# A change to a kernel

A Trainium2 kernel in Tile. Each change is traced through the code before it is run; then its result is given, and at the end why.

## The inputs

From the reference program:

~~~python
D_MODEL = 2048
BATCH = 1
SEQ = 256
DEPTH = 1
POOL_WIDTH = D_MODEL // 2
POOL_WINDOWS = (2, 4, 8, 16)
N_POOL_GROUPS = len(POOL_WINDOWS)
POOL_GROUP = POOL_WIDTH // N_POOL_GROUPS
N_Q_HEADS = 16
N_KV_HEADS = 4
GROUP = N_Q_HEADS // N_KV_HEADS
HEAD_DIM = D_MODEL // N_Q_HEADS
NSA_WIDTH = N_Q_HEADS * HEAD_DIM
KV_WIDTH = N_KV_HEADS * HEAD_DIM
CMP_BLOCK = 32
CMP_STRIDE = 16
CMP_HIDDEN = 2 * HEAD_DIM
SEL_BLOCK = 64
N_SEL = 16
WINDOW = 512
Q_BLOCK = 128
ROPE_THETA = 10000.0
EPS = 1e-6
NEG = -1e30
FORCE = 1e6
N_BRANCHES = 2
IN_SPLITS = (POOL_WIDTH, POOL_WIDTH, NSA_WIDTH, KV_WIDTH, KV_WIDTH, KV_WIDTH, KV_WIDTH,
             KV_WIDTH, KV_WIDTH, NSA_WIDTH, 3 * N_Q_HEADS)
D_IN = sum(IN_SPLITS)
kernel_name = "hybrid_pool_nsa_gated_block"
_drawn_inputs = setup_inputs
def setup_inputs(seed: int = 0) -> dict:
    key = jax.random.key(seed)
    ks = jax.random.split(key, 20)
    f32 = jnp.float32
    nrm = lambda k, shape, fan: jax.random.normal(k, shape, f32) * (fan ** -0.5)
    L = DEPTH
    return {
        "x": jax.random.normal(ks[0], (BATCH, SEQ, D_MODEL), f32),
        "norm_w": 1.0 + 0.05 * jax.random.normal(ks[1], (L, D_MODEL), f32),
        "w_in": nrm(ks[2], (L, D_MODEL, D_IN), D_MODEL),
        "pool_mix": nrm(ks[3], (L, N_POOL_GROUPS, POOL_GROUP, POOL_GROUP), POOL_GROUP),
        "pool_scale": 1.0 + 0.1 * jax.random.normal(ks[4], (L, POOL_WIDTH), f32),
        "cmp_pe_k": 0.1 * jax.random.normal(ks[5], (L, CMP_BLOCK, HEAD_DIM), f32),
        "cmp_w1_k": nrm(ks[6], (L, CMP_BLOCK, HEAD_DIM, CMP_HIDDEN), CMP_BLOCK * HEAD_DIM),
        "cmp_w2_k": nrm(ks[7], (L, CMP_HIDDEN, HEAD_DIM), CMP_HIDDEN),
        "cmp_pe_v": 0.1 * jax.random.normal(ks[8], (L, CMP_BLOCK, HEAD_DIM), f32),
        "cmp_w1_v": nrm(ks[9], (L, CMP_BLOCK, HEAD_DIM, CMP_HIDDEN), CMP_BLOCK * HEAD_DIM),
        "cmp_w2_v": nrm(ks[10], (L, CMP_HIDDEN, HEAD_DIM), CMP_HIDDEN),
        "w_pool_out": nrm(ks[11], (L, POOL_WIDTH, D_MODEL), POOL_WIDTH),
        "w_nsa_out": nrm(ks[12], (L, NSA_WIDTH, D_MODEL), NSA_WIDTH),
        "w_merge": nrm(ks[13], (L, D_MODEL, N_BRANCHES * D_MODEL), D_MODEL),
        "b_merge": 0.01 * jax.random.normal(ks[14], (L, N_BRANCHES * D_MODEL), f32),
        "w_out": nrm(ks[15], (L, D_MODEL, D_MODEL), D_MODEL),
        "final_norm_w": 1.0 + 0.05 * jax.random.normal(ks[16], (D_MODEL,), f32),
    }
def setup_inputs(seed=0):
    import zlib
    import numpy as np
    out = dict(_drawn_inputs(seed))
    spreads = {}
    factors = {'cmp_pe_k': 8.0,
     'cmp_w1_k': 3.357,
     'cmp_w2_k': 3.213,
     'cmp_pe_v': 7.552,
     'b_merge': 47.565}
    for name, (base, spread) in spreads.items():
        noise = np.random.default_rng([zlib.crc32(name.encode()), seed]).standard_normal(out[name].shape)
        drawn = base * np.exp(spread * noise) if base else spread * noise
        out[name] = __import__('jax').numpy.asarray(drawn.astype(out[name].dtype))
    for name, factor in factors.items():
        out[name] = (out[name] * factor).astype(out[name].dtype)
    return out
~~~

## The kernel

This version passes the check below.

~~~python
import math
from collections import deque
import numpy as np
import concourse.bass as bass
import concourse.bacc as bacc
import concourse.tile as tile
from concourse import mybir
from concourse.bass_utils import run_bass_kernel_spmd
F32 = mybir.dt.float32
F32R = mybir.dt.float32r
BF16 = mybir.dt.bfloat16
AF = mybir.ActivationFunctionType
OP = mybir.AluOpType
AX = mybir.AxisListType
PSUM = bass.MemoryType.PSUM
D = 2048
S = 256
KT = D // 128
PW = 1024
NQ, NKV, GRP, HD = 16, 4, 4, 128
KVW = NKV * HD
CB, CS, CH = 32, 16, 256
NCMP = (S - CB) // CS + 1
WINDOWS = (2, 4, 8, 16)
EPS = 1e-6
NEG = -1e30
SCALE = HD ** -0.5
NBR = 3 * NQ
U0 = 0
GP0 = U0 + PW
Q0 = GP0 + PW
KC0 = Q0 + D
VC0 = KC0 + KVW
KS0 = VC0 + KVW
VS0 = KS0 + KVW
KW0 = VS0 + KVW
VW0 = KW0 + KVW
GN0 = VW0 + KVW
GB0 = GN0 + D
PCOLS = list(range(U0, U0 + PW)) + list(range(GP0, GP0 + PW)) + list(range(GB0, GB0 + NBR))
PCH = [(0, 420), (420, 840), (840, 1260), (1260, 1680), (1680, 2096)]
CONST = {}
_off = 0
for _n, _w in (("ident", 128), ("m0", 272), ("m1", 272), ("cos", 128), ("sin", 256), ("inval", 1),
               ("pair", 2), ("ccos", 64), ("csin", 128), ("psc", 8), ("pek", 32), ("pev", 32),
               ("w2k", 256), ("w2v", 256)):
    CONST[_n] = (_off, _off + _w)
    _off += _w
NCONST = _off + (_off % 2)
NB = 1056
def tables():
    half = HD // 2
    inv = (10000.0 ** (-np.arange(half, dtype=np.float64) / half)).astype(np.float32)
    def rot(pos):
        ang = (pos.astype(np.float32)[:, None] * inv[None, :]).astype(np.float64)
        return np.cos(ang).astype(np.float32), np.sin(ang).astype(np.float32)
    t = {}
    t["ident"] = np.eye(128, dtype=np.float32)
    q = np.arange(128)
    causal = np.where(q[None, :] <= q[:, None], 0.0, NEG).astype(np.float32)
    n = np.arange(16)
    end = n * CS + CB - 1
    cm = [np.where((end[None, :] <= (i * 128 + q)[:, None]) & (n < NCMP)[None, :], 0.0, NEG).astype(np.float32)
          for i in range(2)]
    t["m0"] = np.concatenate([cm[0], causal, causal], 1)
    t["m1"] = np.concatenate([cm[1], np.zeros((128, 256), np.float32)], 1)
    c, s = rot(np.arange(S))
    t["cos"] = np.concatenate([c[:128], c[128:]], 1)
    t["sin"] = np.concatenate([-s[:128], s[:128], -s[128:], s[128:]], 1)
    t["inval"] = (q < CB - 1).astype(np.float32)[:, None]
    rows = np.arange(128)
    g = (rows % 32) // 16
    t["pair"] = np.stack([g == 0, g == 1], 1).astype(np.float32)
    c, s = rot(np.arange(NCMP) * CS + CB - 1)
    c, s = np.repeat(c, NKV, 0), np.repeat(s, NKV, 0)
    pad = np.zeros((128 - NCMP * NKV, half), np.float32)
    t["ccos"] = np.concatenate([c, pad], 0)
    t["csin"] = np.concatenate([np.concatenate([-s, s], 1), np.concatenate([pad, pad], 1)], 0)
    tt = np.arange(S)
    band = np.zeros((128, 4, 384), np.float32)
    icnt = np.zeros((4, S), np.float32)
    for gi, w in enumerate(WINDOWS):
        cnt = np.minimum(tt + 1, w).astype(np.float32)
        m = ((tt[:, None] <= tt[None, :]) & (tt[:, None] > tt[None, :] - w)).astype(np.float32)
        m -= np.diag(cnt)
        band[:, gi, :256] = m[:128]
        band[:, gi, 256:] = m[128:, 128:]
        icnt[gi] = 1.0 / cnt
    t["band"] = band.reshape(128, 1536)
    t["icnt"] = np.ascontiguousarray(np.broadcast_to(icnt.reshape(1, 1024), (128, 1024)))
    return t
class Unit:
    def __init__(self, n, mm=None, pre=None, post=None):
        self.n, self.mm, self.pre, self.post = n, mm, pre, post
        self.off = 0
def units_of(kind, i):
    if kind == "mix":
        return 2
    return 4 if kind == "po" else 8
def chunk(kind, i=0):
    return [(kind, i, j) for j in range(units_of(kind, i))]
def plan():
    seq = []
    for two in zip(chunk("p", 0), chunk("p", 1)):
        seq += two
    for c in (("p", 2), ("mix", 0), ("p", 3), ("p", 4), ("kc", 0), ("vc", 0)):
        seq += chunk(*c)
    for w, pair in (("w1k", ("ks", "kw")), ("w1v", ("vs", "vw"))):
        big = chunk(pair[0]) + chunk(pair[1])
        for j, u in enumerate(chunk(w)):
            seq += big[2 * j:2 * j + 2] + [u]
    for i in range(4):
        for kind in ("q", "gn", "m", "po"):
            seq += chunk(kind, i)
    for c in (("m", 4), ("m", 5), ("no", 0), ("no", 1), ("m", 6), ("no", 2), ("m", 7), ("no", 3)):
        seq += chunk(*c)
    for i in range(4):
        seq += chunk("wo", i)
    return seq
KVCOL = {"kc": KC0, "vc": VC0, "ks": KS0, "kw": KW0, "vs": VS0, "vw": VW0}
def columns(kind, i):
    if kind == "p":
        return PCOLS[PCH[i][0]:PCH[i][1]]
    if kind in KVCOL:
        return slice(KVCOL[kind], KVCOL[kind] + KVW)
    if kind == "q":
        return slice(Q0 + i * 512, Q0 + i * 512 + 512)
    if kind == "gn":
        return slice(GN0 + i * 512, GN0 + i * 512 + 512)
    return slice(i * 512, i * 512 + 512)
def width(kind, i):
    return PCH[i][1] - PCH[i][0] if kind == "p" else 512
SOURCE = {"m": "w_merge", "po": "w_pool_out", "no": "w_nsa_out", "wo": "w_out"}
def pack_weights(a):
    packed = {}
    for kind, i, j in plan():
        if j:
            continue
        if kind == "mix":
            m = a["pool_mix"].reshape(4, 2, 128, 256).transpose(2, 0, 1, 3).reshape(128, 2, 1024)
            w = m.transpose(1, 0, 2)
        elif kind in ("w1k", "w1v"):
            w = a["cmp_w1_k" if kind == "w1k" else "cmp_w1_v"].reshape(2, 8, 2, 128, CH).transpose(1, 3, 2, 0, 4)
        else:
            w = a[SOURCE.get(kind, "w_in")]
            w = w.reshape(w.shape[-2], w.shape[-1])[:, columns(kind, i)]
            w = w.reshape(w.shape[0] // 256, 2, 128, -1).transpose(0, 2, 1, 3)
        packed[kind, i] = np.ascontiguousarray(w).reshape(w.shape[0], -1)
    return np.concatenate([packed[kind, i][j] for kind, i, j in plan()])
def body(nc, tc, d, out):
    wts, xT, xn, cst, bic, nwt, bmr, fnw = (d[k] for k in ("wts", "xT", "xn", "cst", "bic", "nwt", "bmr", "fnw"))
    sb = tc.alloc_tile_pool(name="sb", bufs=1)
    cp = tc.alloc_tile_pool(name="cp", bufs=1)
    pp = tc.alloc_tile_pool(name="pp", bufs=1, space=PSUM)
    dp = tc.alloc_tile_pool(name="dp", bufs=1, space=bass.MemoryType.DRAM)
    def blk(dt, name):
        return sb.tile([128, NB], dt, tag="B", bufs=NBLK, name=name)
    def half(dt, name):
        return sb.tile([128, 512], dt, tag="H", bufs=NHALF, name=name)
    def small(cols, name, bufs=4):
        return sb.tile([128, cols], F32, tag=f"s{cols}", bufs=bufs, name=name)
    def psum(tag, name):
        return pp.tile([128, 512], F32, tag=tag, bufs={"P": 4, "S": 2, "T": 2}[tag], name=name)
    mm, act, dve, pool = nc.tensor.matmul, nc.scalar.activation, nc.vector, nc.gpsimd
    def split(hi, lo, src, scale=None, eng=None):
        if scale is None:
            act(hi, src, AF.Copy)
            (eng or dve).tensor_tensor(lo, src, hi.bitcast(F32), op=OP.subtract)
        else:
            act(hi, src, AF.Copy, scale=scale)
            dve.scalar_tensor_tensor(lo, src, scale, hi.bitcast(F32), op0=OP.mult, op1=OP.subtract)
    def split4(parts, srcs):
        for (hi, lo), x in zip(parts, srcs):
            act(hi, x, AF.Copy)
        for (hi, lo), x in zip(parts, srcs):
            dve.tensor_tensor(lo, x, hi.bitcast(F32), op=OP.subtract)
    def mm3(o, ah, al, bh, bl, start, stop):
        mm(o, ah, bh, start=start, stop=False)
        mm(o, ah, bl, start=False, stop=False)
        mm(o, al, bh, start=False, stop=stop)
    nw = cp.tile([128, KT], F32, name="nw")
    ct = cp.tile([128, NCONST], F32, name="ct")
    def C(name):
        a, b = CONST[name]
        return ct[:, a:b]
    rstd = cp.tile([128, 2], F32, name="rstd")
    cosr = cp.tile([128, 2, 64], F32, name="cosr")
    sinr = cp.tile([128, 2, 2, 64], F32, name="sinr")
    gates = cp.tile([128, NQ, 2, 3], F32, name="gates")
    ss2 = cp.tile([128, 2, 5], F32, name="ss2")
    lanes = {k: deque() for k in "eacdb"}
    def later(lane, gen):
        lanes[lane].append(gen)
    def advance():
        for qd in lanes.values():
            if qd:
                try:
                    next(qd[0])
                except StopIteration:
                    qd.popleft()
    def rsqrt(r, v):
        t = small(2, "rt")[:, :v.shape[1]]
        act(r, v, AF.Sqrt)
        dve.reciprocal(r, r)
        dve.tensor_tensor(t, r, r, op=OP.mult)
        dve.tensor_tensor(t, t, v, op=OP.mult)
        dve.tensor_scalar(t, t, -0.5, 1.5, op0=OP.mult, op1=OP.add)
        return t
    def turn(name, srcs, dst):
        r = blk(F32, name + "R")
        for tok, src in enumerate(srcs):
            dve.transpose(r[:, tok * 512:tok * 512 + 512].rearrange("p (b h j) -> p h b j", b=4, h=4),
                          src.rearrange("p (h b j) -> p h b j", h=4, b=4))
            if tok == 0:
                yield
        w = dp.tile([128, 1024], F32, tag="W", bufs=NTURN, name=name + "W")
        pool.dma_start(w, r[:, :1024])
        wv = w.rearrange("(a i) (k b x) -> b i k a x", a=4, k=2, b=4)
        dv = dst[:, :1024].rearrange("p (k a x) -> p k a x", k=2, a=4)
        for b in range(4):
            pool.dma_start(dv[32 * b:32 * b + 32], wv[b])
    def by_head(g):
        return g[:, :1024].rearrange("p (c h j) -> p h c j", h=4, j=32)
    xh, xl = [], []
    def x_piece(j):
        st = half(F32, f"xs{j}")
        if j == 0:
            nc.scalar.dma_start(nw, nwt)
            nc.scalar.dma_start(st[:, :256], xT[j][:, :256])
            act(small(1, "tab"), zeros[0][:, :1], AF.Copy)
            unit_load(0, 0)
            nc.sync.dma_start(st[:, 256:], xT[j][:, 256:])
            unit_load(0, 1)
            unit_load(1, 0)
            unit_load(1, 1)
        else:
            nc.sync.dma_start(st, xT[j])
        if j % 2 == 0:
            xh.append(blk(F32R, f"xh{j}"))
            xl.append(blk(F32R, f"xl{j}"))
        return st
    def x_split(j, st, k):
        kt = 2 * j + k
        o = (kt % 4) * 256
        split(xh[kt // 4][:, o:o + 256], xl[kt // 4][:, o:o + 256], st[:, k * 256:k * 256 + 256],
              scale=nw[:, kt:kt + 1])
    def xs(kt, tok):
        o = (kt % 4) * 256 + tok * 128
        return xh[kt // 4][:, o:o + 128], xl[kt // 4][:, o:o + 128]
    sq = cp.tile([128, 512], F32, name="sq")
    ones = cp.tile([128, 2], F32, name="ones")
    def x_square(j, st):
        if j == 0:
            pool.memset(ones, 1.0)
            act(sq, st, AF.Square)
        else:
            act(st, st, AF.Square)
            pool.tensor_tensor(sq, sq, st, op=OP.add)
    zeros = []
    def warm():
        z = half(BF16, "zero")
        dve.memset(z, 0.0)
        zeros.append(z)
        ps = psum("T", "warm")
        for _ in range(NWARM):
            mm(ps, z[:, :128], z, start=True, stop=True)
    def norms():
        yield
        ps = psum("T", "nrm")
        for tok in range(2):
            for k in range(2):
                o = k * 256 + tok * 128
                mm(ps[:, tok * 2:tok * 2 + 2], sq[:, o:o + 128], ones, start=k == 0, stop=k == 1)
        v = small(2, "rv")
        dve.tensor_scalar(v, ps[:, :4].rearrange("p (t c) -> p t c", t=2)[:, :, 0], 1.0 / D, EPS,
                          op0=OP.mult, op1=OP.add)
        yield
        t = rsqrt(rstd, v)
        dve.tensor_tensor(rstd, rstd, t, op=OP.mult)
        yield
    def rope_tables():
        for tok in range(2):
            r = rstd[:, tok:tok + 1]
            dve.tensor_scalar(cosr[:, tok], C("cos")[:, tok * 64:tok * 64 + 64], r, None, op0=OP.mult)
            dve.tensor_scalar(sinr[:, tok].rearrange("p a b -> p (a b)"),
                              C("sin")[:, tok * 128:tok * 128 + 128], r, None, op0=OP.mult)
        yield
    uh = [None, None]
    ul = [None, None]
    gpn = [None, None]
    mixw = []
    gpT = []
    yph, ypl = [], []
    def evac_p(i, ps):
        c0, c1 = PCH[i]
        for tok in range(2):
            r = rstd[:, tok:tok + 1]
            a, b = c0, min(c1, PW)
            if a < b:
                if uh[tok] is None:
                    uh[tok], ul[tok] = blk(F32R, f"uh{tok}"), blk(F32R, f"ul{tok}")
                split(uh[tok][:, a:b], ul[tok][:, a:b], ps[tok][:, :b - a], scale=r)
                if b < c1:
                    yield
            a, b = max(c0, PW), min(c1, 2 * PW)
            if a < b:
                if gpn[tok] is None:
                    gpn[tok] = blk(F32, f"gpn{tok}")
                act(gpn[tok][:, a - PW:b - PW], ps[tok][:, a - c0:b - c0], AF.Silu, scale=r)
            a, b = 2 * PW, c1
            if a < b:
                act(gates[:, :, tok, :], ps[tok][:, a - c0:b - c0].rearrange("p (h b) -> p h b", b=3),
                    AF.Sigmoid, scale=r)
            if tok == 0:
                yield
        if i == 2:
            later("a", pool_sums())
        if i == 4:
            later("a", pool_mix())
    plh, pll = [], []
    bt = []
    def pool_load():
        bt.extend(blk(F32, f"bt{k}") for k in range(3))
        for k, w in enumerate((1024, 512, 1024)):
            nc.sync.dma_start(bt[k][:, :w], bic[k][:, :w])
    def pool_bands():
        r1 = blk(F32R, "r1")
        r2 = blk(F32R, "r2")
        act(r1[:, :1024], bt[0][:, :1024], AF.Copy)
        act(r2[:, :512], bt[1][:, :512], AF.Copy)
        bt[:2] = [r1, r2]
        yield
    def pool_sums():
        r1, r2, ic = bt
        bt.clear()
        yield
        t = None
        for j in range(9):
            if j:
                split(plh[-1][:, o], pll[-1][:, o], t, eng=pool)
            if j == 8:
                break
            g = j // 2
            ps = psum("T", f"pp{j}")[:, :256]
            c = slice(j * 128, j * 128 + 128)
            mm(ps, uh[0][:, c], r1[:, g * 256:g * 256 + 256], start=True, stop=False)
            mm(ps, ul[0][:, c], r1[:, g * 256:g * 256 + 256], start=False, stop=False)
            mm(ps[:, 128:], uh[1][:, c], r2[:, g * 128:g * 128 + 128], start=False, stop=False)
            mm(ps[:, 128:], ul[1][:, c], r2[:, g * 128:g * 128 + 128], start=False, stop=True)
            t = half(F32, f"pt{j}")[:, :256]
            dve.tensor_tensor(t, ps, ic[:, g * 256:g * 256 + 256], op=OP.mult)
            if j % 4 == 0:
                plh.append(blk(F32R, f"plh{j}"))
                pll.append(blk(F32R, f"pll{j}"))
            o = slice((j % 4) * 256, (j % 4) * 256 + 256)
            yield
    def pool_mix():
        yield
        for k in range(2):
            gpT.append(blk(F32, f"gpT{k}"))
            yield from turn(f"gp{k}", [gpn[tok][:, k * 512:k * 512 + 512] for tok in range(2)], gpT[k])
            yield
        for _ in range(TURN - 1):
            yield
        t = None
        for j in range(9):
            if j:
                split(yph[-1][:, o], ypl[-1][:, o], t, eng=pool)
            if j == 8:
                break
            g, dt = divmod(j, 2)
            ps = psum("T", f"mz{j}")[:, :256]
            for c2 in range(2):
                k = g * 2 + c2
                wh, wl = mixw[k // 4]
                o = (k % 4) * 256 + dt * 128
                ah, al = wh[:, o:o + 128], wl[:, o:o + 128]
                o = (k % 4) * 256
                mm3(ps, ah, al, plh[k // 4][:, o:o + 256], pll[k // 4][:, o:o + 256], c2 == 0, c2 == 1)
            t = half(F32, f"yt{j}")[:, :256]
            o = slice((j % 4) * 256, (j % 4) * 256 + 256)
            dve.scalar_tensor_tensor(t.rearrange("p (c x) -> p c x", c=8), ps.rearrange("p (c x) -> p c x", c=8),
                                     C("psc")[:, j:j + 1], by_head(gpT[j // 4])[:, j % 4], op0=OP.mult, op1=OP.mult)
            if j % 4 == 0:
                yph.append(blk(F32R, f"yph{j}"))
                ypl.append(blk(F32R, f"ypl{j}"))
            yield
    KTt = [blk(F32R, f"KT{h}") for h in range(NKV)]
    Vt = {}
    cst_ = {}
    vstk = cp.tile([96, NKV, 128], F32R, name="vstk")
    def kth(h, a, b):
        return KTt[h][:, a:b], KTt[h][:, 528 + a:528 + b]
    def rope(ps, tok, name):
        a, b = half(F32, name + "a"), half(F32, name + "b")
        v = ps.rearrange("p (h e c) -> p h e c", h=4, e=2)
        bv = b.rearrange("p (h e c) -> p h e c", h=4, e=2)
        cb = cosr[:, tok][:, None, :].to_broadcast([128, 8, 64])
        dve.tensor_tensor(a.rearrange("p (h c) -> p h c", c=64), ps.rearrange("p (h c) -> p h c", c=64), cb, op=OP.mult)
        for e in range(2):
            sbv = sinr[:, tok, e][:, None, :].to_broadcast([128, 4, 64])
            dve.tensor_tensor(bv[:, :, e], v[:, :, 1 - e], sbv, op=OP.mult)
        pool.tensor_tensor(a, a, b, op=OP.add)
        return a
    def evac_ck(kind, ps):
        nat = []
        for tok in range(2):
            t = half(F32, f"{kind}n{tok}")
            act(t, ps[tok], AF.Copy, scale=rstd[:, tok:tok + 1])
            nat.append(t)
            if tok == 0:
                yield
        later("c", comp_in(kind, nat))
    def comp_in(kind, nat):
        A = [blk(F32, f"{kind}A{i}") for i in range(2)]
        st = [blk(F32R, f"{kind}S{i}") for i in range(4)]
        cst_[kind] = st
        pe = C("pek" if kind == "kc" else "pev")
        for tok in range(2):
            ps = psum("T", f"{kind}t{tok}")
            for h in range(4):
                nc.tensor.transpose(ps[:, h * 128:h * 128 + 128], nat[tok][:, h * 128:h * 128 + 128], C("ident"))
            yield
            pv = ps.rearrange("p (h j r) -> p h j r", h=4, r=16)
            for w in range(2):
                j0, j1 = (0, 8 - tok) if w == 0 else (1 - tok, 8)
                n0 = tok * 8 + j0 - w
                o = A[w][:, :960].rearrange("p (r n h) -> p h n r", r=16, h=4)
                for h in range(4):
                    dve.tensor_tensor(o[:, h, n0:n0 + j1 - j0, :], pv[:, h, j0:j1, :],
                                      pe[:, w * 16:w * 16 + 16][:, None, :].to_broadcast([128, j1 - j0, 16]), op=OP.add)
            yield
        for w in range(2):
            for hf in range(2):
                s = st[w * 2 + hf][:, :960].rearrange("p (r m) -> p r m", m=120)
                a = A[w][:, hf * 480:hf * 480 + 480].rearrange("p (r m) -> p r m", m=60)
                split(s[:, :, :60], s[:, :, 60:], a, eng=pool)
            yield
    def mm_w1(kind, j, ps, hl):
        wh, wl = hl
        st = cst_["kc" if kind == "w1k" else "vc"]
        for k in range(2):
            r = 2 * j + k
            for w in range(2):
                s = st[w * 2 + r // 8][:, (r % 8) * 120:(r % 8) * 120 + 120]
                o = k * 512 + w * 256
                mm(ps[:120, :256], s, wh[:, o:o + 256], start=(r == 0 and w == 0), stop=False)
                mm(ps[:120, :256], s, wl[:, o:o + 256], start=False, stop=(r == 15 and w == 1))
    def comp_out(kind, ps):
        sfx = kind[-1]
        t = half(F32, f"c{sfx}o")
        act(t[:120, :256], ps[:120, :256], AF.Copy)
        yield
        yield
        pt = psum("T", f"c{sfx}t")
        for f in range(2):
            nc.tensor.transpose(pt[:, f * 120:f * 120 + 120], t[:120, f * 128:f * 128 + 128], C("ident")[:120, :120])
        pv = pt[:, :240].rearrange("p (f a m) -> p f a m", f=2, a=2)
        t1 = half(F32, f"c{sfx}1")
        h1 = t1[:, :120].rearrange("p (f m) -> p f m", f=2)
        act(h1, pv[:, :, 0], AF.Copy)
        dve.tensor_tensor(h1, pv[:, :, 1], h1, op=OP.add)
        yield
        w2 = C("w2" + sfx)
        if sfx == "k":
            act(h1, h1, AF.Silu)
            yield
            yield
            po = psum("T", "cko")
            for f in range(2):
                mm(po[:60, :128], h1[:, f], w2[:, f * 128:f * 128 + 128], start=f == 0, stop=f == 1)
            kr = half(F32, "ckr")
            x = po[:60, :128]
            cb = C("ccos")[:60, None, :].to_broadcast([60, 2, 64])
            dve.tensor_tensor(kr[:60, :128].rearrange("p (e c) -> p e c", e=2), x.rearrange("p (e c) -> p e c", e=2), cb,
                              op=OP.mult)
            for e in range(2):
                dve.tensor_tensor(kr[:60, 128 + e * 64:192 + e * 64], x[:, 64 - e * 64:128 - e * 64],
                                  C("csin")[:60, e * 64:e * 64 + 64], op=OP.mult)
            dve.tensor_tensor(kr[:60, :128], kr[:60, :128], kr[:60, 128:256], op=OP.add)
            yield
            yield
            pt = psum("T", "ckT")
            nc.tensor.transpose(pt[:, :60], kr[:60, :128], C("ident")[:60, :60])
            pv = pt[:, :60].rearrange("p (n h) -> p h n", h=4)
            split4([kth(h, 0, 15) for h in range(4)], [pv[:, h] for h in range(4)])
            for h in range(4):
                hi, lo = kth(h, 15, 16)
                dve.memset(hi.bitcast(F32), 0.0)
                dve.memset(lo.bitcast(F32), 0.0)
            yield
        else:
            hv = half(F32, "cvh")
            hs = blk(F32, "cvs")
            hvv = hv[:, :120].rearrange("p (f n h) -> p f n h", f=2, h=4)
            act(hv[:, :120].rearrange("p (f m) -> p f m", f=2), h1, AF.Silu)
            hsv = hs[:, :768].rearrange("p (f h c n) -> p f h c n", f=2, h=4, n=16)
            dve.memset(hs[:, :768], 0.0)
            for f in range(2):
                for h in range(4):
                    dve.tensor_copy(hsv[:, f, h, :, :15], hvv[:, f, :, h][:, None, :].to_broadcast([128, 6, 15]))
            yield
            yield
            po = psum("T", "cvo")
            for h in range(4):
                for f in range(2):
                    mm(po[:96, h * 128:h * 128 + 128], hs[:, f * 384 + h * 96:f * 384 + h * 96 + 96],
                       w2[:, f * 128:f * 128 + 128], start=f == 0, stop=f == 1)
            vf = vstk.rearrange("p h e -> p (h e)")
            act(vf, po[:96], AF.Copy)
            dve.tensor_tensor(vf[32:64], po[32:64], vf[32:64].bitcast(F32), op=OP.subtract)
            yield
    def evac_k(kind, ps):
        b = 0 if kind == "ks" else 1
        rot = []
        for tok in range(2):
            rot.append(rope(ps[tok], tok, f"{kind}r{tok}"))
            if tok == 0:
                yield
        later("a", keys(kind, b, rot))
    def keys(kind, b, rot):
        yield
        g = blk(F32, f"{kind}T")
        yield from turn(kind, rot, g)
        for _ in range(2 * TURN):
            yield
        runs = [[KTt[h][:, z + 16 + b * 128:z + 400 + b * 128] for z in (0, 528)] for h in range(4)]
        split4([[runs_of(t) for t in pair] for pair in runs],
               [by_head(g)[:, h].rearrange("p (k a) j -> p k a j", k=2) for h in range(4)])
    def runs_of(t):
        return t.rearrange("p (k a j) -> p k a j", a=4, j=32)[:, ::2]
    def evac_v(kind, ps):
        b = 0 if kind == "vs" else 1
        for tok in range(2):
            t = Vt[tok, b] = blk(F32R, f"V{tok}{b}")
            split(t[:, :512], t[:, 512:1024], ps[tok], scale=rstd[:, tok:tok + 1])
            if tok == 0:
                yield
    qTt, gnT = {}, {}
    def evac_q(i, ps):
        rot = []
        for tok in range(2):
            rot.append(rope(ps[tok], tok, f"q{i}r{tok}"))
            if tok == 0:
                yield
        later("a", queries(i, rot))
    def queries(i, rot):
        yield
        qTt[i] = (blk(F32R, f"qh{i}"), blk(F32R, f"ql{i}"))
        g = blk(F32, f"qT{i}")
        yield from turn(f"q{i}", rot, g)
        for _ in range(TURN):
            yield
        split(*(x[:, :1024].rearrange("p (h c j) -> p h c j", h=4, j=32) for x in qTt[i]), by_head(g))
        for pr in range(2):
            later("b", attend(i, pr))
    def evac_gn(i, ps):
        nat = []
        for tok in range(2):
            t = half(F32, f"gn{i}{tok}")
            act(t, ps[tok], AF.Silu, scale=rstd[:, tok:tok + 1])
            nat.append(t)
        yield
        later("a", gate_t(i, nat))
    def gate_t(i, nat):
        yield
        gnT[i] = blk(F32, f"gnT{i}")
        yield from turn(f"gn{i}", nat, gnT[i])
    yTt = {}
    def attend(hk, pr):
        nm = f"{hk}{pr}"
        Cn = small(192, f"Cn{nm}", bufs=2)
        Cv = Cn.rearrange("p (i c g n) -> p i c g n", i=2, c=3, g=2)
        P1h, P1l, P0 = blk(F32R, f"P1h{nm}"), blk(F32R, f"P1l{nm}"), blk(F32R, f"P0{nm}")
        v1h, v1l = (x[:, :1024].rearrange("p (k g q) -> p k g q", k=4, g=2) for x in (P1h, P1l))
        v0h, v0l = (P0[:, a:a + 512].rearrange("p (k g q) -> p k g q", k=2, g=2) for a in (0, 512))
        qh, ql = qTt[hk]
        Ss, cfs = {}, {}
        SC = ((0, 0, 272, 0, C("m0")), (1, 0, 272, 272, C("m1")), (1, 272, 528, 544, C("m0")[:, 16:]))
        def scores(g, js):
            hd = pr * 2 + g
            if g not in Ss:
                Ss[g] = blk(F32, f"S{nm}{g}")
            Sg = Ss[g]
            for j in js:
                tok, a, b, o, m = SC[j]
                ps = psum("S", f"S{nm}{g}{j}")[:, :b - a]
                qo = hd * 256 + tok * 128
                kh, kl = kth(hk, a, b)
                mm3(ps, qh[:, qo:qo + 128], ql[:, qo:qo + 128], kh, kl, True, True)
                dve.tensor_tensor(Sg[:, o:o + b - a], ps, m, op=OP.add)
        def probs(g):
            Sg = Ss[g]
            mx = small(6, f"mx{nm}{g}")
            sm = small(6, f"sm{nm}{g}")
            dve.tensor_reduce(mx[:, 1:3], Sg[:, 16:272].rearrange("p (b k) -> p b k", b=2), axis=AX.X, op=OP.max)
            t1 = Sg[:, 288:800].rearrange("p (k b c) -> p b k c", k=2, b=2)
            dve.tensor_reduce(mx[:, 4:6], t1, axis=AX.XY, op=OP.max)
            cc = Sg[:, :544].rearrange("p (i c) -> p i c", i=2)[:, :, :16]
            dve.tensor_reduce(mx.rearrange("p (i b) -> p i b", i=2)[:, :, 0], cc, axis=AX.X, op=OP.max)
            dve.tensor_scalar(mx, mx, -1e29, -SCALE, op0=OP.max, op1=OP.mult)
            cfs[g] = mx, sm
        def expo(g):
            Sg = Ss[g]
            mx, sm = cfs[g]
            for i in range(2):
                for b in range(3):
                    k = i * 3 + b
                    s = part(Sg, i, b)
                    act(s, s, AF.Exp, bias=mx[:, k:k + 1], scale=SCALE, accum_out=sm[:, k:k + 1])
        def part(Sg, i, b):
            if b == 0:
                return Sg[:, i * 272:i * 272 + 16]
            if i == 0:
                return Sg[:, b * 128 - 112:b * 128 + 16]
            return Sg[:, 288:800].rearrange("p (k b c) -> p b k c", k=2, b=2)[:, b - 1]
        def weigh(g):
            Sg, sm = Ss[g], cfs[g][1]
            dve.tensor_tensor(sm[:, 0:1], sm[:, 0:1], C("inval"), op=OP.add)
            dve.reciprocal(sm, sm)
            dve.tensor_tensor(sm, sm, gates[:, hk * 4 + pr * 2 + g].rearrange("p i b -> p (i b)"), op=OP.mult)
            for i in range(2):
                dve.tensor_scalar(Cv[:, i, :, g], part(Sg, i, 0)[:, None, :].to_broadcast([128, 3, 16]),
                                  sm[:, i * 3:i * 3 + 1], None, op0=OP.mult)
                for b in range(1, 3):
                    s = part(Sg, i, b)
                    dve.tensor_scalar(s, s, sm[:, i * 3 + b:i * 3 + b + 1], None, op0=OP.mult)
        def turn1(g):
            Sg = Ss[g]
            p1 = psum("T", f"p1{nm}{g}")
            for k in range(4):
                nc.tensor.transpose(p1[:, k * 128:k * 128 + 128], Sg[:, 288 + k * 128:416 + k * 128], C("ident"))
            split(v1h[:, :, g], v1l[:, :, g], p1.rearrange("p (k q) -> p k q", k=4))
        def turn0(g):
            Sg = Ss[g]
            p0 = psum("T", f"p0{nm}{g}")
            for k in range(2):
                nc.tensor.transpose(p0[:, k * 128:k * 128 + 128], Sg[:, 16 + k * 128:144 + k * 128], C("ident"))
            split(v0h[:, :, g], v0l[:, :, g], p0[:, :256].rearrange("p (k q) -> p k q", k=2))
        if pr == 0:
            yield
            yield
        scores(0, (0, 1))
        yield
        scores(0, (2,))
        probs(0)
        yield
        expo(0)
        yield
        scores(1, (0, 1))
        yield
        scores(1, (2,))
        probs(1)
        yield
        weigh(0)
        expo(1)
        yield
        yield
        turn1(0)
        yield
        turn0(0)
        weigh(1)
        yield
        yield
        turn1(1)
        yield
        turn0(1)
        yield
        pc = psum("T", f"pc{nm}")
        for i in range(2):
            nc.tensor.transpose(pc[:96, i * 128:i * 128 + 128], Cn[:, i * 96:i * 96 + 96], C("ident"))
        Pc = half(F32R, f"Pc{nm}")
        Pv = Pc[:96].rearrange("p (i g q) -> p i g q", i=2, g=2)
        pcv = pc[:96, :256].rearrange("p (i q) -> p i q", i=2)
        for g in range(2):
            act(Pv[:, :, g], pcv, AF.Copy, scale=C("pair")[:96, g:g + 1])
            dve.scalar_tensor_tensor(Pv[64:96, :, g], pcv[64:96], C("pair")[64:96, g:g + 1],
                                     Pv[64:96, :, g].bitcast(F32), op0=OP.mult, op1=OP.subtract)
        later("d", values(hk, pr, Pv, v0h, v0l, v1h, v1l))
    def values(hk, pr, Pv, v0h, v0l, v1h, v1l):
        nm = f"{hk}{pr}"
        yield
        yield
        po = psum("T", f"po{nm}")
        pov = po.rearrange("p (g t) -> p g t", g=2)
        hs = slice(hk * 128, hk * 128 + 128)
        hs2 = slice(512 + hk * 128, 640 + hk * 128)
        for i in range(2):
            o = pov[:, :, i * 128:i * 128 + 128]
            mm(o, vstk[:, hk], Pv[:, i], start=True, stop=False)
            n = 2 * (i + 1)
            vh, vl = (v0h, v0l) if i == 0 else (v1h, v1l)
            for k in range(n):
                V = Vt[k // 2, k % 2]
                mm3(o, V[:, hs], V[:, hs2], vh[:, k], vl[:, k], False, k == n - 1)
        yield
        if pr == 0:
            yTt[hk] = (blk(F32R, f"yh{hk}"), blk(F32R, f"yl{hk}"))
        t = half(F32, f"y{nm}")
        cs = slice(pr * 512, pr * 512 + 512)
        dve.tensor_tensor(t.rearrange("p (g c j) -> p g c j", g=2, j=32), po.rearrange("p (g c j) -> p g c j", g=2, j=32),
                          by_head(gnT[hk])[:, pr * 2:pr * 2 + 2], op=OP.mult)
        yield
        split(yTt[hk][0][:, cs], yTt[hk][1][:, cs], t, eng=pool)
    gm = {}
    merged = {}
    mh, ml = [], []
    bbt = {}
    def load_bias(i):
        bbt[i] = half(F32, f"bb{i}")
        nc.sync.dma_start(bbt[i], bmr[:, i * 512:i * 512 + 512].to_broadcast([128, 512]))
    def evac_m(i, ps):
        bb = bbt.pop(i)
        gm[i] = blk(F32, f"gm{i}")
        for tok in range(2):
            t = gm[i][:, tok * 512:tok * 512 + 512]
            dve.scalar_tensor_tensor(t, ps[tok], rstd[:, tok:tok + 1], bb, op0=OP.mult, op1=OP.add)
            yield
        t = gm[i][:, :1024]
        act(t, t, AF.Sigmoid)
    def evac_po(i, ps):
        g = gm.pop(i)
        for tok in range(2):
            if i % 2 == 0:
                merged[tok, i // 2] = blk(F32, f"mg{tok}{i}")
            dve.tensor_tensor(merged[tok, i // 2][:, (i % 2) * 512:(i % 2) * 512 + 512], ps[tok],
                              g[:, tok * 512:tok * 512 + 512], op=OP.mult)
            if tok == 0:
                yield
    def evac_no(i, ps):
        g = gm.pop(4 + i)
        for tok in range(2):
            t = g[:, tok * 512:tok * 512 + 512]
            m = merged[tok, i // 2][:, (i % 2) * 512:(i % 2) * 512 + 512]
            dve.tensor_tensor(t, ps[tok], t, op=OP.mult)
            pool.tensor_tensor(m, m, t, op=OP.add)
            if tok == 0:
                yield
        later("a", merge_t(i))
    def merge_t(i):
        yield
        mh.append(blk(F32R, f"mh{i}"))
        ml.append(blk(F32R, f"ml{i}"))
        o = (i % 2) * 512
        if i == 3:
            for tok in range(2):
                pt = psum("T", f"mT{i}{tok}")
                for h in range(4):
                    nc.tensor.transpose(pt[:, h * 128:h * 128 + 128],
                                        merged[tok, 1][:, o + h * 128:o + h * 128 + 128], C("ident"))
                split(*(x[i][:, :1024].rearrange("p (h t) -> p h t", h=4)[:, :, tok * 128:tok * 128 + 128]
                        for x in (mh, ml)), pt.rearrange("p (h t) -> p h t", h=4))
                if tok == 0:
                    yield
            return
        g = blk(F32, f"mT{i}")
        yield from turn(f"m{i}", [merged[tok, i // 2][:, o:o + 512] for tok in range(2)], g)
        for _ in range(2 * TURN):
            yield
        split(*(x[i][:, :1024].rearrange("p (h c j) -> p h c j", h=4, j=32) for x in (mh, ml)), by_head(g))
    fn = []
    ot = {}
    xrt = {}
    vs_ = {}
    def load_res(i):
        if not fn:
            act(small(1, "warm"), rstd[:, :1], AF.Sqrt)
            for k in range(2):
                f = blk(F32, f"fn{k}")
                nc.sync.dma_start(f[:, :1024], fnw[:, k * 1024:k * 1024 + 1024].to_broadcast([128, 1024]))
                fn.append(f)
        xrt[i] = blk(F32, f"xr{i}")
        nc.sync.dma_start(xrt[i][:, :1024].rearrange("p (t c) -> p t c", t=2),
                          xn.rearrange("(t p) c -> p t c", p=128)[:, :, i * 512:i * 512 + 512])
    def residual(i, tok, ps, a, b, eng):
        if (tok, i // 2) not in ot:
            ot[tok, i // 2] = blk(F32, f"ot{tok}{i}")
        c = slice((i % 2) * 512 + a, (i % 2) * 512 + b)
        o = ot[tok, i // 2][:, c]
        xr = xrt[i][:, tok * 512 + a:tok * 512 + b]
        k = 4 if a else i
        dve.tensor_tensor(xr, ps, xr, op=OP.add)
        def rest():
            act(ps, xr, AF.Square, accum_out=ss2[:, tok, k:k + 1])
            eng.tensor_tensor(o, xr, fn[i // 2][:, c], op=OP.mult)
        return rest
    def evac_wo(i, ps):
        rest = [residual(i, tok, ps[tok], 0, 512, pool) for tok in range(2)]
        for f in rest:
            yield
            f()
    def begin(tok, n):
        v = vs_[tok] = small(1, f"fv{tok}")
        dve.tensor_reduce(v, ss2[:, tok, :n], axis=AX.X, op=OP.add)
        dve.tensor_scalar(v, v, 1.0 / D, EPS, op0=OP.mult, op1=OP.add)
    def finish(tok, n):
        v, r = vs_[tok], small(1, f"fr{tok}")
        dve.tensor_scalar(v, ss2[:, tok, n:n + 1], 1.0 / D, v, op0=OP.mult, op1=OP.add)
        act(r, v, AF.Sqrt)
        t = small(1, f"ft{tok}")
        dve.reciprocal(r, r)
        dve.scalar_tensor_tensor(t, r, v, r, op0=OP.mult, op1=OP.mult)
        dve.tensor_scalar(t, t, -0.5, 1.5, op0=OP.mult, op1=OP.add)
        for k in range(4):
            o = ot[tok, k // 2][:, k % 2 * 512:k % 2 * 512 + 512]
            dve.tensor_scalar(o, o, r, t, op0=OP.mult, op1=OP.mult)
            nc.sync.dma_start(out[tok * 128:tok * 128 + 128, k * 512:k * 512 + 512], o)
    def act_of(kind, kt, tok):
        if kind == "po":
            h, l, k = yph[kt // 4], ypl[kt // 4], kt % 4
        elif kind == "no":
            (h, l), k = yTt[kt // 4], kt % 4
        elif kind == "wo":
            h, l, k = mh[kt // 4], ml[kt // 4], kt % 4
        else:
            return xs(kt, tok)
        o = k * 256 + tok * 128
        return h[:, o:o + 128], l[:, o:o + 128]
    def chunk_units(kind, i):
        w = width(kind, i)
        nk = 8 if kind == "po" else 16
        last = kind == "wo" and i == 3
        ps = {}
        held = []
        def mm_tok(j, hl, k, tok, a=0, b=w):
            wh, wl = hl
            if (tok, a) not in ps:
                ps[tok, a] = psum("S" if (kind, i) == ("p", 1) else "P", f"{kind}{i}{tok}{a}")
            kt = 2 * j + k
            ah, al = act_of(kind, kt, tok)
            mm3(ps[tok, a][:, :b - a], ah, al, wh[:, k * w + a:k * w + b], wl[:, k * w + a:k * w + b],
                kt == 0, kt == nk - 1)
        def mk(j):
            def f(hl):
                for k in range(2):
                    for tok in range(1 if last else 2):
                        mm_tok(j, hl, k, tok)
                if last:
                    held.append((j, hl))
            return f
        evac = {"p": evac_p, "q": evac_q, "gn": evac_gn, "m": evac_m, "po": evac_po, "no": evac_no, "wo": evac_wo}
        def post():
            if last:
                begin(0, 3)
                residual(3, 0, ps[0, 0], 0, 512, dve)()
                finish(0, 3)
                for a in (0, 256):
                    for j, hl in held:
                        for k in range(2):
                            mm_tok(j, hl, k, 1, a, a + 256)
                    residual(3, 1, ps[1, a][:, :256], a, a + 256, dve)()
                    if a == 0:
                        begin(1, 4)
                finish(1, 4)
                return
            p = [ps[t, 0][:, :w] for t in range(2)]
            if kind in evac:
                later("e", evac[kind](i, p))
            else:
                later("e", (evac_ck if kind in ("kc", "vc") else evac_k if kind in ("ks", "kw") else evac_v)(kind, p))
        pre = {"m": load_bias, "wo": load_res}.get(kind)
        n = units_of(kind, i)
        return [Unit(2 * w, mk(j), pre if j == 2 else None, post if j == n - 1 else None) for j in range(n)]
    def w1_units(kind):
        box = []
        def mk(j):
            def f(hl):
                if not box:
                    box.append(psum("S", kind))
                mm_w1(kind, j, box[0], hl)
            return f
        def post():
            later("c", comp_out(kind, box[0]))
        return [Unit(1024, mk(j), None, post if j == 7 else None) for j in range(8)]
    made = {}
    units = []
    for kind, i, j in plan():
        if (kind, i) not in made:
            if kind == "mix":
                made[kind, i] = [Unit(1024, mixw.append) for _ in range(2)]
            elif kind in ("w1k", "w1v"):
                made[kind, i] = w1_units(kind)
            else:
                made[kind, i] = chunk_units(kind, i)
        units.append(made[kind, i][j])
        units[-1].i = i
    off = 0
    for u in units:
        u.off = off
        off += 128 * u.n
    N = len(units)
    raw, hl, xst, xsq = {}, {}, {}, []
    def unit_load(s, k=None):
        u = units[s]
        if s not in raw:
            raw[s] = blk(F32, f"w{s}")
        c = slice(0, u.n) if k is None else slice(k * u.n // 2, (k + 1) * u.n // 2)
        nc.sync.dma_start(raw[s][:, c], wts[u.off:u.off + 128 * u.n].rearrange("(p n) -> p n", p=128)[:, c])
    def load(s):
        if s >= N:
            return
        if s < 16 and s % 2 == 0:
            xst[s] = x_piece(s // 2)
        if s > 1:
            unit_load(s)
        if s == 24:
            nc.sync.dma_start(ct, cst)
        if s == 18:
            pool_load()
        if units[s].pre:
            units[s].pre(units[s].i)
    def cut(s):
        if s >= N:
            return
        u = units[s]
        h, l = blk(F32R, f"h{s}"), blk(F32R, f"l{s}")
        r = raw.pop(s)
        n = u.n // 2
        st = xst.pop(s, None)
        if s < 2:
            for k in range(2):
                o = slice(k * n, k * n + n)
                if s == 0 and k == 0:
                    dve.tensor_copy(h[:, o], r[:, o])
                else:
                    act(h[:, o], r[:, o], AF.Copy)
                if s == 0 and k == 0:
                    dve.tensor_tensor(l[:, o], r[:, o], h[:, o].bitcast(F32), op=OP.subtract)
                    for x in range(2):
                        x_split(0, st, x)
                else:
                    dve.tensor_tensor(l[:, o], r[:, o], h[:, o].bitcast(F32), op=OP.subtract)
        else:
            if st is not None:
                for k in range(2):
                    x_split(s // 2, st, k)
            split(h[:, :u.n], l[:, :u.n], r[:, :u.n])
        if s % 2 and s < 16:
            x_square(s // 2, xsq.pop())
        if st is not None:
            xsq.append(st)
        hl[s] = (h, l)
    warm()
    loaded = cutted = 0
    for s in range(N):
        more = min(max(0, (s - (N - 28)) // 3), 5)
        while loaded <= min(s + AHEAD + more, N - 1):
            load(loaded)
            loaded += 1
        while cutted <= min(s + CUT + more, N - 1):
            cut(cutted)
            cutted += 1
        u = units[s]
        u.mm(hl.pop(s))
        if s == 14:
            later("e", norms())
        if s == 34:
            later("c", rope_tables())
        if s == 20:
            later("a", pool_bands())
        if u.post:
            u.post()
        advance()
    assert not any(lanes.values()), "work left over"
    for p in (dp, pp, cp, sb):
        p.release()
NBLK = 46
NHALF = 8
NWARM = 8
AHEAD = 6
TURN = 4
NTURN = 4
CUT = 3
def build():
    nc = bacc.Bacc("TRN2", target_bir_lowering=False, num_devices=1, dynamic_dma_scratch_size=2048)
    return nc
def kernel(**inputs):
    a = {k: np.asarray(v) for k, v in inputs.items()}
    t = tables()
    x = a["x"].reshape(S, D)
    arrays = {}
    arrays["wts"] = pack_weights(a)
    arrays["xT"] = np.ascontiguousarray(x.T.reshape(8, 2, 128, S).transpose(0, 2, 1, 3)).reshape(8, 128, 512)
    arrays["xn"] = np.ascontiguousarray(x)
    t["psc"] = np.ascontiguousarray(a["pool_scale"].reshape(8, 128).T)
    t["pek"] = np.ascontiguousarray(a["cmp_pe_k"].reshape(CB, HD).T)
    t["pev"] = np.ascontiguousarray(a["cmp_pe_v"].reshape(CB, HD).T)
    t["w2k"] = np.ascontiguousarray(a["cmp_w2_k"].reshape(2, 128, HD).transpose(1, 0, 2)).reshape(128, 256)
    t["w2v"] = np.ascontiguousarray(a["cmp_w2_v"].reshape(2, 128, HD).transpose(1, 0, 2)).reshape(128, 256)
    cst = np.zeros((128, NCONST), np.float32)
    for k, (lo, hi) in CONST.items():
        cst[:, lo:hi] = t[k]
    arrays["cst"] = cst
    band = t["band"].reshape(128, 4, 384)
    bic = np.zeros((3, 128, 1024), np.float32)
    bic[0] = band[:, :, :256].reshape(128, 1024)
    bic[1, :, :512] = band[:, :, 256:].reshape(128, 512)
    bic[2] = t["icnt"]
    arrays["bic"] = bic
    arrays["nwt"] = np.ascontiguousarray(a["norm_w"].reshape(KT, 128).T)
    arrays["bmr"] = np.ascontiguousarray(a["b_merge"].reshape(1, 2 * D))
    arrays["fnw"] = np.ascontiguousarray(a["final_norm_w"].reshape(1, D))
    nc = build()
    d = {k: nc.dram_tensor(k, v.shape, F32, kind="ExternalInput").ap() for k, v in arrays.items()}
    out = nc.dram_tensor("out", (S, D), F32, kind="ExternalOutput").ap()
    with tile.TileContext(nc) as tc:
        with tc.manual_schedule():
            body(nc, tc, d, out)
    r = run_bass_kernel_spmd(nc, [arrays], core_ids=[0])
    return r.results[0]["out"].reshape(1, S, D)
~~~

## The check

Each version is built for the chip and then run in the instruction-level simulator with its race detector on. The run must end, and the outputs must be finite and agree with the reference within bounds. A version can fail by a data race, a semaphore race, a deadlock, NaN or inf, wrong values, a read of memory that it has not written, or a refusal by the build. The simulator fills memory that was never written with NaN and refuses most reads of bytes that still belong to an earlier tile. Tile gives a tile its slot at its first write; tiles of one tag take their slots in the order in which the code first writes them, while other ready work may be reordered; a deadlock over slots is found when the kernel is built. The race detector takes semaphore waits and drains, with what follows from them, as order. Queue order serves between TensorE's matmuls and transposes, except in the row-tile case below; on another engine it does not order a compute instruction's write after an earlier compute instruction's read, whatever the distance. It also counts as data races, when nothing orders them, two engines on one PSUM bank and 32-partition quadrant, reads included; two matmuls from different row tiles of one tiling mode into one bank and quadrant; and two Pool instructions in which different Q7 cores both read or both write the same 16 partitions, the cores being counted from each operand's start partition. A wait on an engine's compute instruction covers its earlier compute instructions. Most reads of SBUF or PSUM bytes last written under another tensor's name are refused, padding included.

## Change 1, to the kernel above

~~~diff
--- before.py
+++ after.py
@@ -188,7 +188,7 @@
     sinr = cp.tile([128, 2, 2, 64], F32, name="sinr")
     gates = cp.tile([128, NQ, 2, 3], F32, name="gates")
     ss2 = cp.tile([128, 2, 5], F32, name="ss2")
-    lanes = {k: deque() for k in "eacdb"}
+    lanes = {k: deque() for k in "eacdwb"}
     def later(lane, gen):
         lanes[lane].append(gen)
     def advance():
@@ -571,9 +571,6 @@
         nm = f"{hk}{pr}"
         Cn = small(192, f"Cn{nm}", bufs=2)
         Cv = Cn.rearrange("p (i c g n) -> p i c g n", i=2, c=3, g=2)
-        P1h, P1l, P0 = blk(F32R, f"P1h{nm}"), blk(F32R, f"P1l{nm}"), blk(F32R, f"P0{nm}")
-        v1h, v1l = (x[:, :1024].rearrange("p (k g q) -> p k g q", k=4, g=2) for x in (P1h, P1l))
-        v0h, v0l = (P0[:, a:a + 512].rearrange("p (k g q) -> p k g q", k=2, g=2) for a in (0, 512))
         qh, ql = qTt[hk]
         Ss, cfs = {}, {}
         SC = ((0, 0, 272, 0, C("m0")), (1, 0, 272, 272, C("m1")), (1, 272, 528, 544, C("m0")[:, 16:]))
@@ -625,18 +622,28 @@
                 for b in range(1, 3):
                     s = part(Sg, i, b)
                     dve.tensor_scalar(s, s, sm[:, i * 3 + b:i * 3 + b + 1], None, op0=OP.mult)
-        def turn1(g):
+        G = {}
+        def turn_p(g):
             Sg = Ss[g]
-            p1 = psum("T", f"p1{nm}{g}")
-            for k in range(4):
-                nc.tensor.transpose(p1[:, k * 128:k * 128 + 128], Sg[:, 288 + k * 128:416 + k * 128], C("ident"))
-            split(v1h[:, :, g], v1l[:, :, g], p1.rearrange("p (k q) -> p k q", k=4))
-        def turn0(g):
-            Sg = Ss[g]
-            p0 = psum("T", f"p0{nm}{g}")
-            for k in range(2):
-                nc.tensor.transpose(p0[:, k * 128:k * 128 + 128], Sg[:, 16 + k * 128:144 + k * 128], C("ident"))
-            split(v0h[:, :, g], v0l[:, :, g], p0[:, :256].rearrange("p (k q) -> p k q", k=2))
+            r = blk(F32, f"R{nm}{g}")
+            rv = r[:, :768].rearrange("p (b k j) -> p k b j", b=4, j=32)
+            for k, o in ((0, 16), (2, 288), (4, 544)):
+                dve.transpose(rv[:, k:k + 2], Sg[:, o:o + 256].rearrange("p (k b j) -> p k b j", k=2, b=4))
+            n = 768
+            if g:
+                dve.transpose(r[:, 768:960].rearrange("p (c i j) -> p i c j", c=3, j=32),
+                              Cn.rearrange("p (i c j) -> p i c j", i=2, j=32))
+                n = 960
+            w = dp.tile([128, 960], F32, tag="Wp", bufs=NTURN, name=f"Wp{nm}{g}")
+            pool.dma_start(w[:, :n], r[:, :n])
+            t = G[g] = blk(F32, f"G{nm}{g}")
+            for b in range(4):
+                pool.dma_start(t[32 * b:32 * b + 32, :768].rearrange("p (a x) -> p a x", a=4),
+                               w[:, b * 192:b * 192 + 192].rearrange("(a i) x -> i a x", a=4))
+            if g:
+                for c in range(3):
+                    pool.dma_start(t[32 * c:32 * c + 32, 768:1024].rearrange("p (a x) -> p a x", a=4),
+                                   w[:, 768 + c * 64:832 + c * 64].rearrange("(a i) x -> i a x", a=4))
         if pr == 0:
             yield
             yield
@@ -655,27 +662,35 @@
         weigh(0)
         expo(1)
         yield
-        yield
-        turn1(0)
-        yield
-        turn0(0)
+        turn_p(0)
+        yield
         weigh(1)
         yield
-        yield
-        turn1(1)
-        yield
-        turn0(1)
-        yield
-        pc = psum("T", f"pc{nm}")
-        for i in range(2):
-            nc.tensor.transpose(pc[:96, i * 128:i * 128 + 128], Cn[:, i * 96:i * 96 + 96], C("ident"))
+        turn_p(1)
+        later("w", cut_p(hk, pr, G))
+    def cut_p(hk, pr, G):
+        nm = f"{hk}{pr}"
+        for _ in range(TURN):
+            yield
+        P1h, P1l, P0 = blk(F32R, f"P1h{nm}"), blk(F32R, f"P1l{nm}"), blk(F32R, f"P0{nm}")
+        v1h, v1l = (x[:, :1024].rearrange("p (k g q) -> p k g q", k=4, g=2) for x in (P1h, P1l))
+        v0h, v0l = (P0[:, a:a + 512].rearrange("p (k g q) -> p k g q", k=2, g=2) for a in (0, 512))
+        for g in range(2):
+            t = G[g][:, :768].rearrange("p (a k j) -> p k a j", a=4, j=32)
+            q4 = [x[:, :, g].rearrange("p k (a j) -> p k a j", j=32) for x in (v1h, v1l, v0h, v0l)]
+            split(q4[0], q4[1], t[:, 2:])
+            yield
+            split(q4[2], q4[3], t[:, :2])
+            if g == 0:
+                yield
         Pc = half(F32R, f"Pc{nm}")
         Pv = Pc[:96].rearrange("p (i g q) -> p i g q", i=2, g=2)
-        pcv = pc[:96, :256].rearrange("p (i q) -> p i q", i=2)
+        pcv = G[1][:96, 768:1024].rearrange("p (a i j) -> p i a j", a=4, j=32)
         for g in range(2):
-            act(Pv[:, :, g], pcv, AF.Copy, scale=C("pair")[:96, g:g + 1])
-            dve.scalar_tensor_tensor(Pv[64:96, :, g], pcv[64:96], C("pair")[64:96, g:g + 1],
-                                     Pv[64:96, :, g].bitcast(F32), op0=OP.mult, op1=OP.subtract)
+            hi = Pv[:, :, g].rearrange("p i (a j) -> p i a j", j=32)
+            act(hi, pcv, AF.Copy, scale=C("pair")[:96, g:g + 1])
+            dve.scalar_tensor_tensor(hi[64:96], pcv[64:96], C("pair")[64:96, g:g + 1],
+                                     hi[64:96].bitcast(F32), op0=OP.mult, op1=OP.subtract)
         later("d", values(hk, pr, Pv, v0h, v0l, v1h, v1l))
     def values(hk, pr, Pv, v0h, v0l, v1h, v1l):
         nm = f"{hk}{pr}"
~~~

### Trace

1. The hunks in order.
- `lanes` gains "w" between "d" and "b".
- `attend` loses P1h, P1l and P0 (tag B).
- `turn1`/`turn0`, which used tag T PSUM, become `turn_p`. It uses tag B tiles R and G, and DRAM tag Wp of [128, 960].
- The tail of `attend` loses yields and queues `cut_p`.
- `cut_p` allocates P1h, P1l, P0 and Pc and fills them from G. Its last two operations read `pcv` from SBUF instead of PSUM.

2. Index map of `turn_p`. `rv` splits 768 as b=4, k=6, j=32. The three trips put Sg 16:272 in k 0,1, 288:544 in k 2,3 and 544:800 in k 4,5. After 32x32 block transposes, r[32a+i, b, k, j] = S[32a+j, k, 32b+i]. The four DMAs read `w[:, b*192:b*192+192]` as "(a i) x -> i a x", so G[32b+i, a, k, j] = S[32a+j, k, 32b+i]. That places the key on the partition and the query at 32a+j. `cut_p` views it as "p (a k j) -> p k a j", sending k 2..5 to v1 and k 0,1 to v0. `values` pairs k with `Vt[k // 2, k % 2]`, the same chunk order. The map is right.

3. Index map of Cn. 192 = i(2) x c(3) x 32, stored at r 768 + c*64 + i*32 + j. The loop over c writes G[32c+i', 768 + a*64 + i*32 + j]. `pcv` reads "p (a i j) -> p i a j" on 96 partitions. Row 32c + 16g + n meets `pair`, whose g is (rows % 32)//16, so this is right too.

4. Is anything read unwritten? For g=0, n=768: w[:, :768] is written, and only b*192 up to 768 is read. For g=1 all 960 columns are written. Cn is complete only after both `weigh` calls, and `turn_p(1)` follows `weigh(1)`. Of G[1], columns 768:1024 are written on partitions 0..95 and read as `[:96, 768:1024]`. Every read has a writer under its own name.

5. Are the DMA patterns legal? The SBUF side steps partitions in dim 0 only: 32 partitions, then a, then x. The (a i) reordering is on the DRAM side, as the Trainium skill's DMA page advises. Each block load has 128 runs of 768 bytes, fewer than the 256 runs of a load in `turn`. The read of w after the write of w runs between tiles that Tile tracks.

6. Step timing. q0 is posted at s=113 and `queries` ends at 120, where `attend(0,0)` starts. New `attend(0,0)`: scores at 122, `weigh(0)` at 127, `turn_p(0)` at 128, `weigh(1)` at 129, `turn_p(1)` at 130. Lane w precedes b, so `cut_p` starts at 131, yields through 134, splits at 135 to 138, and `values` runs from 139 to 143. `attend(0,1)` runs from 131 to 139, and its values end at 152. Head 3 adds 84, so they end at 236. Chunk no0 begins at 234 and reads yTt[3] only from its unit j=6, s=240. No missing key, and the lanes empty.

7. Is there a slot deadlock on tag B (46)? Around s=215: x 8, KT3 1, V 4, yph/ypl 4, yTt 6, merged 4, q 2, gnT 1, gm 1 = 31. G0, G1 and the next S add 3. Weights at their peak add 12: 4 raw tiles and 8 h/l tiles. The sum is 46. R1 may briefly be a 47th, but its DMA frees it without further help. At the same step the old code has P 3 plus one S, so 47, and PE matmuls free the h/l tiles. Around s=191: base 29, S 2, G 2, P 2 or 3, weights 9, at most 45 in `advance`; KT2 and q then drop out. At s=220: base 26 + S 2 + G 2 + P 3 = 33. No cycle appears.

8. Other tags. H: Pc is live from 138 to 141 and from 147 to 150, beside at most two nat tiles, one bias tile and one y tile, which is under 8. s6 (4 slots): the earlier sm is last read at 129 and the next mx is written at 132. Cn (2 slots) now dies sooner. Tag T loses users.

9. Operand shapes of the splits. `split(q4[0], q4[1], t[:, 2:])` has a source with k step 32, a step 192, j step 1, so three free dimensions. ScalarE and `tensor_tensor` already take that many in `queries`, with `by_head(g)`. The new `dve.transpose` calls have [2,4,32] and [2,3,32], like the [4,4,32] in `turn`. These close.

10. What about the last operation? `dve.scalar_tensor_tensor(hi[64:96], pcv[64:96], C("pair")[64:96, g:g + 1], hi[64:96].bitcast(F32), ...)`. The output folds to two dimensions: i step 256, and (a j) contiguous. `pcv` has i step 32 (2), a step 64 (4), j step 1 (32). Since 32 steps of j reach the next i, not the next a, no pair adjacent in iteration order i, a, j folds: a*64 is not contiguous with j, and i is not a multiple of the a run. Three free dimensions remain.

11. Does this instruction carry three? "DVE: scalar operands, raw-bit mode, write accounting and state across instructions" in the Trainium skill says the layout with three 3-D patterns, `s3s3d3_tt`, has no immediates. It is the `tensor_tensor` form. `scalar_tensor_tensor` has the same three tensors and needs scalar fields in a 64-byte instruction as well, which points to shorter patterns. Its other uses never exceed two: `pool_mix` has [8, 32], the old `pcv` had [2, 128], and `x_split` and `evac_m` one. The skill does not print this instruction's own layout, so the limit is inferred.

12. Quadrants for the same instruction: all SBUF inputs start at partition 64, so the two-input hang condition does not arise. The F32R output is read back as F32 under the same tile name.

13. Weighing. Dataflow, slots and lane timing hold. The one exposed place is the three-dimensional `pcv` in `scalar_tensor_tensor`, met at build on every schedule if the layout holds two. A refusal by the build is the forecast, with a pass as the alternative should three dimensions be accepted.

Verdict before the run: the build refuses it (chance of passing: 42 in 100).

### Result

The version was refused by the build.

~~~text
AssertionError: scalar_tensor_tensor: in0 lowers to [[1056, 32], [32, 2], [64, 4], [1, 32]], which has 3 free dimensions of more than one element; the compiler back end takes at most two besides the partition dimension (contiguous dimensions merge: slice or rearrange the operand so that they do, or issue one scalar_tensor_tensor per outer index) (the compiler back end: "ScalarTensorTensor instruction requires 2D or 3D inputs")
  line 1023, in kernel: body(nc, tc, d, out)
  line 978, in body: advance()
  line 198, in advance: next(qd[0])
  line 692, in cut_p: dve.scalar_tensor_tensor(hi[64:96], pcv[64:96], C("pair")[64:96, g:g + 1],
~~~

## Trying a fix

Steps 10 and 11 found this fault: in `cut_p` the message's [32, 2], [64, 4], [1, 32] are i, a and j of `pcv[64:96]`, three free dimensions against two allowed. A repair can fix i per instruction, leaving a and j; no other `scalar_tensor_tensor` operand printed has three.

~~~diff
--- before.py
+++ after.py
@@ -690,6 +690,7 @@
             hi = Pv[:, :, g].rearrange("p i (a j) -> p i a j", j=32)
             act(hi, pcv, AF.Copy, scale=C("pair")[:96, g:g + 1])
-            dve.scalar_tensor_tensor(hi[64:96], pcv[64:96], C("pair")[64:96, g:g + 1],
-                                     hi[64:96].bitcast(F32), op0=OP.mult, op1=OP.subtract)
+            for i in range(2):
+                dve.scalar_tensor_tensor(hi[64:96, i], pcv[64:96, i], C("pair")[64:96, g:g + 1],
+                                         hi[64:96, i].bitcast(F32), op0=OP.mult, op1=OP.subtract)
         later("d", values(hk, pr, Pv, v0h, v0l, v1h, v1l))
     def values(hk, pr, Pv, v0h, v0l, v1h, v1l):
~~~

With i fixed, `pcv[64:96, i]` keeps [64, 4] and [1, 32], and `hi[64:96, i]` is 128 contiguous elements, so both fit. The two instructions cover disjoint halves of the same values and add no tile. The risk is what the refusal hid: tag B near its 46 slots around s=215, or an index slip in the DRAM turn. The trace's counts and maps leave a pass likelier. Chance of passing: 77 in 100.

The patched version passed the check.

The pass confirms that the limit on free dimensions was the only fault the check met: slots, lane order and values of the patched version held, though it was not run on a chip. The patch cures the fault, since each instruction really has two free dimensions. It adds one instruction per g and gives up no part of the change. The Cn loads in `turn_p` could instead place i outside a in G; that was not tried.

## Why change 1 failed

The deciding rule comes from the message: `scalar_tensor_tensor` takes at most two free dimensions besides the partition dimension, counted after contiguous ones merge. Before the change the same call was protected by its operands: `pcv` was "p (i q) -> p i q" of contiguous PSUM, which merges to one dimension, and the output had i step 256 with q contiguous.

On a chip. The build refuses this version, so no program exists and nothing reaches a chip.

The trace in hindsight. The forecast of a refusal was right, and steps 10 and 13 decided it. Step 11 inferred the limit of two from `s3s3d3_tt` and the 64-byte instruction; calling that layout "the `tensor_tensor` form" is also an inference, and only the message states the limit. Its survey of the other uses holds.

Step 6 recounts correctly: 113, 120, 130, 138, 143, 152, 236 and 240. Step 7's 33 at s=220 leaves out the weight tiles that its other sums include; nine more give 42, still below 46. Its base of 26 also still counts `KT3` and the two q tiles, last read at s=219, so it is 3 too high, on the safe side. Step 8's "at most" for tag H is wrong as written: it omits the two `rope` tiles of q1 at s=141. Its conclusion stands, since the sum does not reach 8.

The pass of the patched version bears out the conclusions on index maps, slots and lanes in steps 2 to 8. It does not test each count. It also shows that the operands of step 9 are accepted.

To carry over. When the view of any `scalar_tensor_tensor` operand changes, in PSUM or in SBUF, write out each operand's steps and counts, merge neighbours, and check that at most two free dimensions remain. Three dimensions accepted by `tensor_tensor` or an activation do not show that this instruction takes them.
